# Start-up order of the stream DMAs, adaLN matmuls and S5 input tables, plus wider adaLN matmuls and a later take of the per-step adaLN vectors

A Trainium2 kernel in raw Bass, reviewed for correctness before it was run.

## The reference

~~~python
import math
import jax
import jax.numpy as jnp
from jax import lax
import numpy as np
D_MODEL = 1024
BATCH = 1
SEQ = 128
DEPTH = 1
DEC_BATCH = 1
DEC_SEQ = 512
PAST_LEN = 128
GRID_W = 64
RMS_EPS = 1e-6
S5_WIDTH = D_MODEL // 2
S5_GROUP = 16
S5_GROUPS = S5_WIDTH // S5_GROUP
S5_STATE = 64
HG_HEADS = 4
HG_DK = 128
HG_DV = (D_MODEL // 2) // HG_HEADS
HG_WIDTH = HG_HEADS * HG_DV
HG_KW = HG_HEADS * HG_DK
HG_CHUNK = 64
N_EXPERTS = 16
N_GROUPS = 4
EXPERTS_PER_GROUP = N_EXPERTS // N_GROUPS
TOP_K = 2
D_FF = D_MODEL
MOE_BLOCK = 128
IN_COLS = S5_WIDTH + 3 * HG_KW + 2 * HG_WIDTH + 2 * D_MODEL
IN_SPLITS = (S5_WIDTH, S5_WIDTH + HG_KW, S5_WIDTH + 2 * HG_KW, S5_WIDTH + 3 * HG_KW,
             S5_WIDTH + 3 * HG_KW + HG_WIDTH, S5_WIDTH + 3 * HG_KW + 2 * HG_WIDTH,
             S5_WIDTH + 3 * HG_KW + 2 * HG_WIDTH + D_MODEL)
kernel_name = 'hybrid_s5_hgrn2_moe_diffusion_step'
def rmsnorm(x, w):
    xf = x.astype(jnp.float32)
    y = xf * lax.rsqrt(jnp.mean(xf * xf, axis=-1, keepdims=True) + RMS_EPS)
    return y.astype(x.dtype) * w
def adaln(cvec, w_ada, b_ada):
    m = jax.nn.silu(cvec) @ w_ada + b_ada
    return jnp.split(m[:, None, :], 6, axis=-1)
def grid_pos_embed(rows, dtype):
    f32 = jnp.float32
    r = jnp.repeat(jnp.arange(rows, dtype=f32), GRID_W)
    col = jnp.tile(jnp.arange(GRID_W, dtype=f32), rows)
    quarter = D_MODEL // 4
    omega = 1.0 / (10000.0 ** (jnp.arange(quarter, dtype=f32) / quarter))
    def axis_embed(p):
        ang = p[:, None] * omega[None, :]
        return jnp.concatenate([jnp.sin(ang), jnp.cos(ang)], axis=-1)
    return jnp.concatenate([axis_embed(r), axis_embed(col)], axis=-1).astype(dtype)
def s5_scan(bu, lam_bar):
    a = jnp.broadcast_to(lam_bar, bu.shape)
    def combine(e1, e2):
        a1, b1 = e1
        a2, b2 = e2
        return a1 * a2, a2 * b1 + b2
    return lax.associative_scan(combine, (a, bu), axis=1)[1]
def s5_mixer(u, h0, lam_re, lam_im, log_step, b_re, b_im, c_re, c_im, s5_d, w_glu, b_glu):
    f32 = jnp.float32
    bsz, L, _ = u.shape
    uf = u.astype(f32).reshape(bsz, L, S5_GROUPS, S5_GROUP)
    uc = uf.astype(jnp.complex64)
    b_c = lax.complex(b_re.astype(f32), b_im.astype(f32))
    c_c = lax.complex(c_re.astype(f32), c_im.astype(f32))
    total = None
    finals = []
    for d in range(2):
        lam = lax.complex(jnp.minimum(lam_re[d].astype(f32), -1e-4), lam_im[d].astype(f32))
        step = jnp.exp(log_step[d].astype(f32))[:, None]
        lam_bar = jnp.exp(lam * step)
        b_bar = ((lam_bar - 1.0) / lam)[:, :, None] * b_c
        ud = uc if d == 0 else uc[:, ::-1]
        bu = jnp.einsum('blgc,gpc->blgp', ud, b_bar)
        if h0 is not None:
            bu = bu.at[:, 0].add(lam_bar * h0[:, d])
        st = s5_scan(bu, lam_bar)
        finals.append(st[:, -1])
        st = st if d == 0 else st[:, ::-1]
        total = st if total is None else total + st
    y = jnp.einsum('gcp,blgp->blgc', c_c, total).real + s5_d.astype(f32) * uf
    g = jax.nn.gelu(y.reshape(bsz, L, S5_WIDTH))
    out = g * jax.nn.sigmoid(g @ w_glu.astype(f32) + b_glu.astype(f32))
    return out.astype(u.dtype), jnp.stack(finals, axis=1)
def gla_chunked(q, k, v, logf, h0):
    bsz, L, H, _ = q.shape
    dv = v.shape[-1]
    n = L // HG_CHUNK
    def chunks(t):
        return t.reshape(bsz, n, HG_CHUNK, H, t.shape[-1]).transpose(1, 0, 3, 2, 4)
    tri = jnp.tril(jnp.ones((HG_CHUNK, HG_CHUNK), dtype=bool))[:, :, None]
    def step(S, blk):
        qb, kb, vb, gb = blk
        bcum = jnp.cumsum(gb, axis=2)
        rel = bcum[:, :, :, None, :] - bcum[:, :, None, :, :]
        decay = jnp.exp(jnp.where(tri, rel, -jnp.inf))
        att = jnp.einsum('bhtd,bhsd,bhtsd->bhts', qb, kb, decay)
        o = jnp.einsum('bhts,bhsv->bhtv', att, vb) + jnp.einsum('bhtd,bhdv->bhtv', qb * jnp.exp(bcum), S)
        btot = bcum[:, :, -1:]
        S = S * jnp.exp(btot[:, :, 0])[..., None] + jnp.einsum('bhsd,bhsv->bhdv', kb * jnp.exp(btot - bcum), vb)
        return S, o
    S, o = lax.scan(step, h0, (chunks(q), chunks(k), chunks(v), chunks(logf)))
    return o.transpose(1, 0, 3, 2, 4).reshape(bsz, L, H, dv), S
def hgrn2_mixer(q_in, f_fwd, f_bwd, i_in, g_out, h0, lb, norm_w):
    f32 = jnp.float32
    bsz, L, _ = q_in.shape
    q = jax.nn.silu(q_in.astype(f32).reshape(bsz, L, HG_HEADS, HG_DK)) * (HG_DK ** -0.5)
    v = i_in.astype(f32).reshape(bsz, L, HG_HEADS, HG_DV)
    total = None
    finals = []
    for d, f_raw in enumerate((f_fwd, f_bwd)):
        f = lb[d] + (1.0 - lb[d]) * jax.nn.sigmoid(f_raw.astype(f32))
        f = f.reshape(bsz, L, HG_HEADS, HG_DK)
        k, logf = 1.0 - f, jnp.log(f)
        args = (q, k, v, logf) if d == 0 else (q[:, ::-1], k[:, ::-1], v[:, ::-1], logf[:, ::-1])
        s0 = jnp.zeros((bsz, HG_HEADS, HG_DK, HG_DV), f32) if h0 is None else h0[:, d]
        o, S = gla_chunked(*args, s0)
        finals.append(S)
        o = o if d == 0 else o[:, ::-1]
        total = o if total is None else total + o
    o = total * lax.rsqrt(jnp.mean(total * total, axis=-1, keepdims=True) + RMS_EPS)
    o = o.reshape(bsz, L, HG_WIDTH) * norm_w.astype(f32) * jax.nn.silu(g_out.astype(f32))
    return o.astype(q_in.dtype), jnp.stack(finals, axis=1)
def moe_ffn(x, router_w, router_b, w_gate, w_up, w_down):
    f32 = jnp.float32
    n_tok, dm = x.shape
    scores = jax.nn.sigmoid(x.astype(f32) @ router_w.astype(f32))
    sel = (scores + router_b.astype(f32)).reshape(n_tok, N_GROUPS, EXPERTS_PER_GROUP)
    group_score = lax.top_k(sel, 2)[0].sum(-1)
    best = jnp.argmax(group_score, axis=-1)
    in_group = jnp.take_along_axis(sel, best[:, None, None], axis=1)[:, 0]
    _, local = lax.top_k(in_group, TOP_K)
    expert = best[:, None] * EXPERTS_PER_GROUP + local
    wts = jnp.take_along_axis(scores, expert, axis=1)
    wts = wts / jnp.sum(wts, axis=-1, keepdims=True)
    n_slots = n_tok * TOP_K
    flat_e = expert.reshape(-1)
    order = jnp.argsort(flat_e)
    e_sorted = flat_e[order]
    counts = jnp.zeros((N_EXPERTS,), jnp.int32).at[flat_e].add(1)
    padded = (counts + MOE_BLOCK - 1) // MOE_BLOCK * MOE_BLOCK
    pad_end = jnp.cumsum(padded)
    pad_start = pad_end - padded
    raw_start = jnp.cumsum(counts) - counts
    dest = pad_start[e_sorted] + jnp.arange(n_slots, dtype=jnp.int32) - raw_start[e_sorted]
    n_blocks = -(-n_slots // MOE_BLOCK) + N_EXPERTS
    tok = order // TOP_K
    xb = jnp.zeros((n_blocks * MOE_BLOCK, dm), x.dtype).at[dest].set(x[tok])
    blk_expert = jnp.minimum(
        jnp.searchsorted(pad_end, jnp.arange(n_blocks, dtype=jnp.int32) * MOE_BLOCK, side='right'),
        N_EXPERTS - 1)
    def expert_block(args):
        xe, e = args
        return (jax.nn.silu(xe @ w_gate[e]) * (xe @ w_up[e])) @ w_down[e]
    yb = lax.map(expert_block, (xb.reshape(n_blocks, MOE_BLOCK, dm), blk_expert)).reshape(-1, dm)
    y_slot = yb[dest] * wts.reshape(-1)[order][:, None].astype(x.dtype)
    return jax.ops.segment_sum(y_slot, tok, num_segments=n_tok)
def trunk_layer(x, cvec, s5_h0, hg_h0, lb, w_ada, b_ada, norm1_w, norm2_w, w_in,
                lam_re, lam_im, log_step, b_re, b_im, c_re, c_im, s5_d, w_glu, b_glu,
                hg_norm_w, w_br_s5, w_br_hg, w_out, router_w, router_b, w_gate, w_up, w_down):
    shift1, scale1, gate1, shift2, scale2, gate2 = adaln(cvec, w_ada, b_ada)
    h = rmsnorm(x, norm1_w) * (1.0 + scale1) + shift1
    u, q_in, f_fwd, f_bwd, i_in, g_out, gate_s5, gate_hg = jnp.split(h @ w_in, IN_SPLITS, axis=-1)
    y_s5, s5_fin = s5_mixer(u, s5_h0, lam_re, lam_im, log_step, b_re, b_im, c_re, c_im, s5_d, w_glu, b_glu)
    y_hg, hg_fin = hgrn2_mixer(q_in, f_fwd, f_bwd, i_in, g_out, hg_h0, lb, hg_norm_w)
    merged = jax.nn.sigmoid(gate_s5) * (y_s5 @ w_br_s5) + jax.nn.sigmoid(gate_hg) * (y_hg @ w_br_hg)
    x = x + gate1 * (merged @ w_out)
    h = rmsnorm(x, norm2_w) * (1.0 + scale2) + shift2
    bsz, L, _ = x.shape
    ffn = moe_ffn(h.reshape(bsz * L, D_MODEL), router_w, router_b, w_gate, w_up, w_down)
    x = x + gate2 * ffn.reshape(bsz, L, D_MODEL)
    return x, s5_fin, hg_fin
def setup_inputs(seed: int = 0) -> dict:
    key = jax.random.key(seed)
    ks = iter(jax.random.split(key, 40))
    f32 = jnp.float32
    def nrm(shape, scale):
        return scale * jax.random.normal(next(ks), shape, f32)
    G, P = S5_GROUPS, S5_STATE
    n_idx = jnp.arange(P, dtype=f32)
    return {
        'x_prompt': nrm((BATCH, SEQ, D_MODEL), 1.0),
        'x_sample': nrm((DEC_BATCH, DEC_SEQ, D_MODEL), 1.0),
        'state_s5_re': nrm((DEC_BATCH, DEPTH, 2, G, P), 0.3),
        'state_s5_im': nrm((DEC_BATCH, DEPTH, 2, G, P), 0.3),
        'state_hg': nrm((DEC_BATCH, DEPTH, 2, HG_HEADS, HG_DK, HG_DV), 0.3),
        'c': nrm((DEC_BATCH, D_MODEL), 1.0),
        'c_ctx': nrm((D_MODEL,), 1.0),
        'w_ada': nrm((DEPTH, D_MODEL, 6 * D_MODEL), 0.5 * D_MODEL ** -0.5),
        'b_ada': nrm((DEPTH, 6 * D_MODEL), 0.01),
        'norm1_w': 1.0 + nrm((DEPTH, D_MODEL), 0.01),
        'norm2_w': 1.0 + nrm((DEPTH, D_MODEL), 0.01),
        'w_in': nrm((DEPTH, D_MODEL, IN_COLS), D_MODEL ** -0.5),
        's5_lam_re': -0.5 + nrm((DEPTH, 2, G, P), 0.01),
        's5_lam_im': math.pi * n_idx + nrm((DEPTH, 2, G, P), 0.01),
        's5_log_step': jax.random.uniform(next(ks), (DEPTH, 2, G), f32, math.log(1e-3), math.log(1e-1)),
        's5_b_re': nrm((DEPTH, G, P, S5_GROUP), (2 * S5_GROUP) ** -0.5),
        's5_b_im': nrm((DEPTH, G, P, S5_GROUP), (2 * S5_GROUP) ** -0.5),
        's5_c_re': nrm((DEPTH, G, S5_GROUP, P), (2 * P) ** -0.5),
        's5_c_im': nrm((DEPTH, G, S5_GROUP, P), (2 * P) ** -0.5),
        's5_d': nrm((DEPTH, G, S5_GROUP), 0.5),
        's5_w_glu': nrm((DEPTH, S5_WIDTH, S5_WIDTH), S5_WIDTH ** -0.5),
        's5_b_glu': nrm((DEPTH, S5_WIDTH), 0.01),
        'hg_lb_logits': nrm((DEPTH, 2, HG_KW), 0.1),
        'hg_norm_w': 1.0 + nrm((DEPTH, HG_WIDTH), 0.01),
        'w_br_s5': nrm((DEPTH, S5_WIDTH, D_MODEL), S5_WIDTH ** -0.5),
        'w_br_hg': nrm((DEPTH, HG_WIDTH, D_MODEL), HG_WIDTH ** -0.5),
        'w_out': nrm((DEPTH, D_MODEL, D_MODEL), D_MODEL ** -0.5),
        'router_w': nrm((D_MODEL, N_EXPERTS), D_MODEL ** -0.5),
        'router_b': nrm((N_EXPERTS,), 0.01),
        'moe_w_gate': nrm((DEPTH, N_EXPERTS, D_MODEL, D_FF), D_MODEL ** -0.5),
        'moe_w_up': nrm((DEPTH, N_EXPERTS, D_MODEL, D_FF), D_MODEL ** -0.5),
        'moe_w_down': nrm((DEPTH, N_EXPERTS, D_FF, D_MODEL), D_FF ** -0.5),
        'norm_f_w': 1.0 + nrm((D_MODEL,), 0.01),
    }
def reference(x_prompt, x_sample, state_s5_re, state_s5_im, state_hg, c, c_ctx, w_ada, b_ada,
              norm1_w, norm2_w, w_in, s5_lam_re, s5_lam_im, s5_log_step, s5_b_re, s5_b_im,
              s5_c_re, s5_c_im, s5_d, s5_w_glu, s5_b_glu, hg_lb_logits, hg_norm_w, w_br_s5,
              w_br_hg, w_out, router_w, router_b, moe_w_gate, moe_w_up, moe_w_down, norm_f_w):
    f32 = jnp.float32
    probs = jax.nn.softmax(hg_lb_logits.astype(f32), axis=0)
    lower_bounds = jnp.cumsum(probs, axis=0) - probs[0]
    rows = x_sample.shape[1] // GRID_W
    xs = x_sample + grid_pos_embed(rows, x_sample.dtype)[None]
    xp = x_prompt
    new_s5, new_hg = [], []
    for l in range(DEPTH):
        lw = (lower_bounds[l], w_ada[l], b_ada[l], norm1_w[l], norm2_w[l], w_in[l],
              s5_lam_re[l], s5_lam_im[l], s5_log_step[l], s5_b_re[l], s5_b_im[l], s5_c_re[l], s5_c_im[l],
              s5_d[l], s5_w_glu[l], s5_b_glu[l], hg_norm_w[l], w_br_s5[l], w_br_hg[l], w_out[l],
              router_w, router_b, moe_w_gate[l], moe_w_up[l], moe_w_down[l])
        xp, s5_fin, hg_fin = trunk_layer(xp, c_ctx[None], None, None, *lw)
        new_s5.append(s5_fin)
        new_hg.append(hg_fin)
        s5_h0 = lax.complex(state_s5_re[:, l].astype(f32), state_s5_im[:, l].astype(f32))
        xs, _, _ = trunk_layer(xs, c, s5_h0, state_hg[:, l].astype(f32), *lw)
    y_prompt = rmsnorm(xp, norm_f_w)
    y_sample = rmsnorm(xs, norm_f_w)
    s5_all = jnp.stack(new_s5, axis=1)
    new_state_s5_re = s5_all.real.astype(state_s5_re.dtype)
    new_state_s5_im = s5_all.imag.astype(state_s5_im.dtype)
    new_state_hg = jnp.stack(new_hg, axis=1).astype(state_hg.dtype)
    return (y_prompt, y_sample, new_state_s5_re, new_state_s5_im, new_state_hg)
_drawn_inputs = setup_inputs
def setup_inputs(seed=0):
    import zlib
    import numpy as np
    out = dict(_drawn_inputs(seed))
    spreads = {}
    factors = {'state_s5_re': 4.221,
     'state_s5_im': 3.894,
     'state_hg': 25.378,
     'b_ada': 2.894,
     'norm1_w': 5.432,
     'norm2_w': 3.853,
     's5_lam_re': 23.486,
     's5_c_re': 4.122,
     's5_c_im': 4.676,
     's5_w_glu': 3.43,
     's5_b_glu': 8.0,
     'hg_norm_w': 8.0,
     'norm_f_w': 29.385}
    for name, (base, spread) in spreads.items():
        noise = np.random.default_rng([zlib.crc32(name.encode()), seed]).standard_normal(out[name].shape)
        drawn = base * np.exp(spread * noise) if base else spread * noise
        out[name] = jnp.asarray(drawn.astype(out[name].dtype))
    for name, factor in factors.items():
        out[name] = (out[name] * factor).astype(out[name].dtype)
    return out
~~~

## The kernel before

This version passed the check below.

Parts that the change does not touch are left out, as marked.

~~~python
import numpy as np
import concourse.bass as bass
from concourse import mybir
from contextlib import ExitStack
F32 = mybir.dt.float32
I32 = mybir.dt.int32
U8 = mybir.dt.uint8
ALU = mybir.AluOpType
ACT = mybir.ActivationFunctionType
AX = mybir.AxisListType
P = 128
D = 1024
KD = D // P
SAMPLE = 512
PROMPT = 128
TOK = SAMPLE + PROMPT
HALF = TOK // 2
CH = TOK // P
SCH = SAMPLE // P
EPS = 1e-6
BLK = 8
NB = TOK // BLK
SB = SAMPLE // BLK
PB = PROMPT // BLK
GROUPS, STATE, GC = 32, 64, 16
PAIRS = GROUPS // 2
SLOT = 2 * 2 * PAIRS
KW = (2 * BLK - 1) * GC
TWO_PI = 6.283185307179586
MAGIC = 12582912.0
HEADS = 4
LEVELS = 7
TINY = 2.0 ** -60
EXPERTS, EGROUPS, EPG = 16, 4, 4
OVER = 9
NBLK = EXPERTS + OVER
DFF = 1024
KF = DFF // P
T_ADA1, T_U, T_Q, T_FF, T_FB, T_V, T_ADA2, T_GLU, T_ADA3, T_G, T_MERGE = 0, 16, 20, 24, 28, 32, 36, 46, 48, 70, 74
TILES = T_MERGE + 3 * KD
RING = 6
ADA_MID = T_GLU - T_ADA2
SMALL = {}
# ... lines 44 to 50 left out
SMALL_COLS = _at
CONST = {"ident": (0, 128), "ones": (128, 128), "before": (256, 128), "reset_f": (384, 640), "reset_b": (1024, 640),
         "lower": (1664, 16), "eps": (1680, 1)}
CONST_COLS = 1696
def hybrid_step(nc, x_t, x_rows, pos_rows, small, const, masks, stream, w_out, norm_f, hg_state, router_w,
                w_gate, w_up, w_down, y_rows, s5_new, hg_new):
    ctx = ExitStack()
    with ctx:
        def sem(name):
            return ctx.enter_context(nc.semaphore(name))
# ... lines 61 to 171 left out
        ps = ctx.enter_context(nc.psum_tensor("ps", [P, 8, 512], F32))
# ... lines 173 to 175 left out
        def pair_flat(job):
            n = job % 3
            return ps[:, 2 * n:2 * n + 2, :]
        def bank(job):
            return ps[:, 6 + job % 2, :]
        u_dram = nc.dram_tensor("u_scratch", [4, P, BLK, NB], F32, kind="Internal").ap()
        g_dram = nc.dram_tensor("g_scratch", [GROUPS, GC, BLK, NB], F32, kind="Internal").ap()
        x_sorted = nc.dram_tensor("x_sorted", [(NBLK + 1) * P, D], F32, kind="Internal").ap()
        y_sorted = nc.dram_tensor("y_sorted", [NBLK * P, D], F32, kind="Internal").ap()
        small_in = sem("small_in")
        x_in = sem("x_in")
        const_in = sem("const_in")
        masks_in = sem("masks_in")
        tile_in = [sem(f"tile_in{s}") for s in range(RING)]
        tile_used = sem("tile_used")
# ... lines 191 to 230 left out
        got_in = [sem(f"got_in{s}") for s in range(CH)]
        c_ready = sem("c_ready")
        step_ready = sem("step_ready")
        lb_sub = sem("lb_sub")
# ... lines 235 to 269 left out
        A = {}
# ... lines 271 to 276 left out
        V = {}
        for name, count in (("ada1", 1), ("k", 4), ("ada2", 1), ("kv", 8), ("diag", 5), ("node", 14 * (CH + 1)), ("o", 5),
                            ("br", 32), ("row", 16), ("wo", 10), ("prefix", 1)):
            V[name] = n
            n += count
        def par(name):
            a, m = SMALL[name]
            return sm[:, a:a + m]
        def con(name):
            a, m = CONST[name]
            return cst[:, a:a + m]
        def bc(ap, axis, m):
            shape = list(ap.shape)
            return ap.unsqueeze(axis).broadcast_to(tuple(shape[:axis] + [m] + shape[axis:]))
        ident, ones = con("ident"), con("ones")
        START = 36
        STEPS = [(d, l) for d in range(2) for l in range(LEVELS)]
        ADA_AT = [16 + ADA_MID + (32 - ADA_MID) * s // len(STEPS) for s in range(len(STEPS) + 1)]
        block = ctx.enter_context(nc.Block())
        @block.sync
        def _(sp):
            sp.dma_start(sm[:, :], small).then_inc(small_in, 16)
            sp.dma_start(x_tt[:, :, :], x_t).then_inc(x_in, 16)
            sp.dma_start(cst[:, :], const).then_inc(const_in, 16)
            sp.dma_start(mask_f[:, :, :], masks).then_inc(masks_in, 16)
            for s in range(RING):
                sp.dma_start(ring[:, s, :, :], stream[s, :, :, :]).then_inc(tile_in[s], 16)
            with sp.Fori(1, TILES // RING) as i:
                for s in range(RING):
                    sp.wait_ge(tile_used, i * RING + (s - RING + 1))
                    sp.dma_start(ring[:, s, :, :], stream[bass.ds(i * RING + s, 1), :, :, :]
                                 .rearrange("a p k c -> p (a k) c")).then_inc(tile_in[s], 16)
            for t in range(TILES // RING * RING, TILES):
                sp.wait_ge(tile_used, t - RING + 1)
                sp.dma_start(ring[:, t % RING, :, :], stream[t, :, :, :]).then_inc(tile_in[t % RING], 16)
            sp.wait_ge(y_hg_ready, CH)
            sp.dma_start(wo[:, :, :], w_out).then_inc(wo_in, 16)
            sp.wait_ge(hg_out, 32)
            for c in range(2):
                sp.dma_start(xp[:, c, 0, :], x_rows[c, :, :]).then_inc(xp_in[c], 16)
                sp.dma_start(xp[:, c, 1, :], pos_rows[c, :, :]).then_inc(xp_in[c], 16)
            sp.wait_ge(tile_used, TILES)
            sp.dma_start(nf_row[:, :], norm_f[0:1, :].partition_broadcast(P)).then_inc(norm_f_in, 16)
            for c in range(2, CH):
                sp.wait_ge(x2_ready, c - 1)
                sp.dma_start(xp[:, c % 2, 0, :], x_rows[c, :, :]).then_inc(xp_in[c % 2], 16)
                if c < SCH:
                    sp.dma_start(xp[:, c % 2, 1, :], pos_rows[c, :, :]).then_inc(xp_in[c % 2], 16)
            sp.wait_ge(h2_ready, CH)
# ... lines 326 to 357 left out
        def _(pool):
            steps = [0]
            def done(ins):
                steps[0] += 1
                ins.then_inc(pool_step, 1)
                pool.wait_ge(pool_step, steps[0])
            pool.wait_ge(masks_in, 16)
            nc.gpsimd.tensor_copy(mask[:, :, :], mask_f[:, :, :]).then_inc(mask_ready, 1)
            pool.wait_ge(mask_ready, 1)
            pool.wait_ge(act_took, A["u"] + 4)
# ... lines 368 to 380 left out
            for d in range(2):
                table = pw if d == 0 else pwr
                c_re = bc(par("c_re").rearrange("p (g c) -> p g c", c=GC), 2, BLK + 1)
                c_im = bc(par("c_im").rearrange("p (g c) -> p g c", c=GC), 2, BLK + 1)
                p_re = bc(table[:, :, 0, d * PAIRS:(d + 1) * PAIRS].rearrange("p n g -> p g n"), 3, GC)
                p_im = bc(table[:, :, 1, d * PAIRS:(d + 1) * PAIRS].rearrange("p n g -> p g n"), 3, GC)
                t = tmp[:, 0:PAIRS * (BLK + 1) * GC].rearrange("p (g n c) -> p g n c", g=PAIRS, c=GC)
                m_re, m_im = m_lhs[:, d, 0, :, :, :], m_lhs[:, d, 1, :, :, :]
# ... lines 389 to 445 left out
        def _(act):
            eps = con("eps")
            act.wait_ge(small_in, 16)
            nc.scalar.activation(csil[:, :, :], par("cvec").rearrange("p (k v) -> p k v", v=2), ACT.Silu)\
                .then_inc(c_ready, 1)
            nc.scalar.activation(lt[:, 2, :], par("log_step"), ACT.Exp).then_inc(step_ready, 1)
            act.wait_ge(lb_sub, 1)
            nc.scalar.activation(lb[:, :], lb[:, :], ACT.Exp).then_inc(lb_exp, 1)
            act.wait_ge(x_ready, 1)
            nc.scalar.activation(x_sq[:, :, :], x_tt[:, :, :], ACT.Square).then_inc(sq_ready, 1)
            act.wait_ge(angle_ready, 1)
            nc.scalar.activation(lt[:, 3, :], lt[:, 8, :], ACT.Exp)
            nc.scalar.activation(lt[:, 6, :], lt[:, 4, :], ACT.Sin)
            nc.scalar.activation(lt[:, 7, :], lt[:, 4, :], ACT.Sin, scale=0.5).then_inc(sin_ready, 1)
            act.wait_ge(const_in, 16)
            act.wait_ge(for_act, A["ss1"] + 1)
            nc.scalar.activation(rms[:, :, :], pair(A["ss1"]), ACT.Sqrt, scale=1.0 / D, bias=eps)\
# ... lines 463 to 536 left out
            for d in range(2):
                act.wait_ge(e_sub, 17 + d)
                nc.scalar.activation(ex[:, :, :], (ff if d == 0 else fb)[:, :, :], ACT.Exp).then_inc(e_exp, 1)
            act.wait_ge(node_ready, len(STEPS))
            for m in range(4):
                take(A["g"] + m, halves(g_hg[:, m, :]), ACT.Silu)
# ... lines 543 to 597 left out
        def _(dve):
# ... lines 599 to 611 left out
            def pos_add():
                xs = x_tt[:, :, 0:SAMPLE].rearrange("p k (r c) -> p k r c", c=64)
                row = bc(par("pos_row").rearrange("p (k r) -> p k r", r=8), 3, 64)
                col = bc(par("pos_col").rearrange("p (k c) -> p k c", c=64), 2, 8)
                for k in range(4):
                    vec.tensor_tensor(xs[:, k, :, :], xs[:, k, :, :], row[:, k, :, :], ALU.add)
# ... lines 618 to 634 left out
            vec.tensor_tensor(lb[:, :], par("lb_logits"), par("lb_logits"), ALU.subtract).then_inc(lb_sub, 1)
            dve.wait_ge(x_in, 16)
            pos_add()
            lr, step, mag, ang, kk, sn, sh, tt, den, fr, fi = (lt[:, j, :] for j in (0, 2, 3, 4, 5, 6, 7, 8, 9, 10, 11))
# ... lines 639 to 694 left out
            for d in range(2):
                f_re = bc(fr[:, d * PAIRS:(d + 1) * PAIRS], 2, GC)
                f_im = bc(fi[:, d * PAIRS:(d + 1) * PAIRS], 2, GC)
                o_re = bbar[:, 0, d, 0:PAIRS * GC].rearrange("p (g c) -> p g c", c=GC)
                o_im = bbar[:, 1, d, 0:PAIRS * GC].rearrange("p (g c) -> p g c", c=GC)
                note(vec.tensor_tensor(o_re, f_re, b_re, ALU.mult))
                done(vec.tensor_tensor(t256, f_im, b_im, ALU.mult))
                done(vec.tensor_tensor(o_re, o_re, t256, ALU.subtract))
                note(vec.tensor_tensor(o_im, f_re, b_im, ALU.mult))
                done(vec.tensor_tensor(t256, f_im, b_re, ALU.mult))
                done(vec.tensor_tensor(o_im, o_im, t256, ALU.add))
            def input_matrices(d):
                table = pwr[:, 1:BLK + 1, :, :] if d == 0 else pw[:, 0:BLK, :, :]
                p_re = bc(table[:, :, 0, d * PAIRS:(d + 1) * PAIRS].rearrange("p n g -> p g n"), 3, GC)
                p_im = bc(table[:, :, 1, d * PAIRS:(d + 1) * PAIRS].rearrange("p n g -> p g n"), 3, GC)
                bb_re = bc(bbar[:, 0, d, 0:PAIRS * GC].rearrange("p (g c) -> p g c", c=GC), 2, BLK)
                bb_im = bc(bbar[:, 1, d, 0:PAIRS * GC].rearrange("p (g c) -> p g c", c=GC), 2, BLK)
                t = tmp[:, 0:PAIRS * BLK * GC].rearrange("p (g n c) -> p g n c", g=PAIRS, c=GC)
                g_re, g_im = gpre[d][:, 0, :, :, :], gpre[d][:, 1, :, :, :]
                note(vec.tensor_tensor(g_re, p_re, bb_re, ALU.mult))
                done(vec.tensor_tensor(t, p_im, bb_im, ALU.mult))
                done(vec.tensor_tensor(g_re, g_re, t, ALU.subtract))
                note(vec.tensor_tensor(g_im, p_re, bb_im, ALU.mult))
                done(vec.tensor_tensor(t, p_im, bb_re, ALU.mult))
                vec.tensor_tensor(g_im, g_im, t, ALU.add).then_inc(gpre_ready, 1)
            input_matrices(0)
            dve.wait_ge(act_took, A["ss1"] + 1)
            done(vec.reciprocal(rms[:, :, :], rms[:, :, :]))
            rstd = rms[:, :, :].rearrange("p a t -> p (a t)")
            note(vec.tensor_tensor(x_tt[:, :, :], x_tt[:, :, :], bc(rstd, 1, KD), ALU.mult))
            def vectors(job, j0, count):
                dve.wait_ge(for_dve, job + 1)
                bias = bc(par("b_ada")[:, j0:j0 + count], 2, 2)
                src = bank(job)[:, 0:2 * count].rearrange("p (j v) -> p j v", v=2)
                took(vec.tensor_tensor(mod[:, j0:j0 + count, :], src, bias, ALU.add), job)
            vectors(V["ada1"], 0, 16)
            done(vec.scalar_tensor_tensor(scale1[:, :, :], mod[:, 8:16, :], 1.0, bc(par("norm1"), 2, 2), ALU.add,
                                          ALU.mult))
            for k in range(KD):
                for cv, (lo, hi) in enumerate(((0, SAMPLE), (SAMPLE, TOK))):
                    last = vec.tensor_scalar(h_t[:, k, lo:hi], x_tt[:, k, lo:hi], scale1[:, k, cv:cv + 1],
                                             mod[:, k, cv:cv + 1], ALU.mult, ALU.add)
            last.then_inc(h_ready, 1)
            dve.wait_ge(h_ready, 1)
            input_matrices(1)
            done(vec.tensor_tensor(dmat[:, :, :], bc(par("s5_d"), 2, GC), bc(par("id16"), 1, 8), ALU.mult))
            dve.wait_ge(act_took, A["q"] + 4)
            note(vec.tensor_scalar(q[:, :, :], q[:, :, :], float(P) ** -0.5, None, ALU.mult))
            dve.wait_ge(for_act, A["gt"] + 8)
            note(vec.tensor_copy(xh[:, 0, :], par("h0")))
            done(vec.memset(xh[:, SB, :], 0.0))
            dve.wait_ge(act_took, A["x"] + 8)
            for i in range(SB - 1):
                two = i < PB
                h_in = xh[:, i:i + SB + 1:SB, :] if two else xh[:, i:i + 1, :]
                h_out = xh[:, i + 1:i + SB + 2:SB, :] if two else xh[:, i + 1:i + 2, :]
                m = 2 if two else 1
                t1, t2 = sc1[:, 0:m, :], sc2[:, 0:m, :]
                note(vec.tensor_tensor(t1, h_in, bc(arep[:, :], 1, m), ALU.mult))
                for a in range(m):
                    swapped = h_in[:, a, :].rearrange("p (d r g) -> p d r g", d=2, r=2)[:, :, ::-1, :]
                    note(vec.tensor_tensor(t2[:, a, :].rearrange("p (d r g) -> p d r g", d=2, r=2), swapped,
                                           aimp[:, :].rearrange("p (d r g) -> p d r g", d=2, r=2), ALU.mult))
                dve.wait_ge(dve_step, steps[0] - m)
                note(vec.tensor_tensor(t1, t1, h_out, ALU.add))
                settle()
                done(vec.tensor_tensor(h_out, t1, t2, ALU.add))
            vec.nop().then_inc(scan_done, 1)
            for n in range(4):
                job = V["k"] + n
                dve.wait_ge(for_dve, job + 1)
                src = bank(job).rearrange("p (j d c) -> p j d c", j=2, d=2)
                cols = kc[:, 4 * (n // 2) + n % 2:4 * (n // 2) + n % 2 + 3:2, :]
                note(vec.tensor_copy(cols[:, :, 0:P], src[:, :, 1, :]))
# ... lines 769 to 780 left out
            settle()
            vectors(V["ada2"], 16, ADA_MID)
            dve.wait_ge(for_act, A["y"] + 4)
            dve.wait_ge(const_in, 16)
            for d in range(2):
                f_all, k_all = (ff, kf) if d == 0 else (fb, kb)
# ... lines 787 to 817 left out
            for n in range(8):
# ... lines 819 to 821 left out
                dve.wait_ge(for_dve, job + 1)
                src = bank(job).rearrange("p (h v) -> p h v", h=HEADS)
                if c == SCH:
                    last = vec.tensor_copy(st[:, d, SCH, :, :], src)
# ... lines 826 to 832 left out
            dve.wait_ge(for_act, A["kt"] + 10)
            vec.tensor_tensor(node_x[1][:, :, :], kf[:, :, :], kb[:, :, :], ALU.add).then_inc(diag_ready, 1)
            def take_diag():
                for c in range(CH):
                    job = V["diag"] + c
                    dve.wait_ge(for_dve, job + 1)
                    took(vec.tensor_tensor(att[:, c, :, :], bank(job).rearrange("p (h t) -> p h t", h=HEADS),
                                           bc(ident, 1, HEADS), ALU.mult), job)
            def take_nodes(s):
                d, l = STEPS[s]
                dve.wait_ge(mask_ready, 1)
                half = (P // 2) >> l
                side = 1 - d
                def queries(ap):
                    return ap.rearrange("p (h n w c) -> p h n w c", h=HEADS, w=2, c=half)[:, :, :, side, :]
                for c in range(CH):
                    job = V["node"] + s * (CH + 1) + c
                    dve.wait_ge(for_dve, job + 1)
                    of = mask[:, d * LEVELS + l, :].rearrange("p (n w c) -> p n w c", w=2, c=half)[:, :, side, :]
                    vec.copy_predicated(queries(att[:, c, :, :].rearrange("p h t -> p (h t)")), bc(of, 1, HEADS),
                                        queries(bank(job))).then_inc(dve_took, 1)
                vectors(V["node"] + s * (CH + 1) + CH, ADA_AT[s], ADA_AT[s + 1] - ADA_AT[s])
            for s, (d, l) in enumerate(STEPS):
                half = (P // 2) >> l
                f_all, k_all = (ff, kf) if d == 0 else (fb, kb)
                def nodes(t):
                    return t[:, :, :].rearrange("p h t -> p (h t)").rearrange("p (n w c) -> p n w c", w=2, c=half)
                b, e, x, kv, qv = nodes(f_all), nodes(ex), nodes(node_x[s % 2]), nodes(k_all), nodes(q)
                n = HEADS * TOK // (2 * half)
                left, right = b[:, :, 0, :], b[:, :, 1, :]
                mid = (left[:, :, half - 1:half] if d == 0 else right[:, :, 0:1]).broadcast_to((P, n, half))
                one = vec.tensor_tensor(e[:, :, 0, :], mid, left, ALU.subtract) if d == 0 else \
                    vec.tensor_tensor(e[:, :, 0, :], left, mid, ALU.subtract)
                note(one)
                two = vec.tensor_tensor(e[:, :, 1, :], right, mid, ALU.subtract) if d == 0 else \
                    vec.tensor_tensor(e[:, :, 1, :], mid, right, ALU.subtract)
                two.then_inc(e_sub, 1)
                if s == 0:
                    take_diag()
                else:
                    take_nodes(s - 1)
                dve.wait_ge(e_exp, 3 + s)
                note(vec.tensor_tensor(x[:, :, 0, :], (kv if d == 0 else qv)[:, :, 0, :], e[:, :, 0, :], ALU.mult))
                vec.tensor_tensor(x[:, :, 1, :], (qv if d == 0 else kv)[:, :, 1, :], e[:, :, 1, :], ALU.mult)\
                    .then_inc(node_ready, 1)
                dve.wait_ge(node_ready, s + 1)
            vec.nop().then_inc(e_sub, 1)
            take_nodes(len(STEPS) - 1)
            dve.wait_ge(dve_took, V["node"] + (CH + 1) * len(STEPS))
            note(vec.scalar_tensor_tensor(scale2[:, :, :], mod[:, 32:40, :], 1.0, bc(par("norm2"), 2, 2), ALU.add,
                                          ALU.mult))
            vec.nop().then_inc(att_ready, 1)
            for d in range(2):
                dve.wait_ge(e_exp, 17 + d)
                vec.tensor_tensor(node_x[d][:, :, :], q[:, :, :], ex[:, :, :], ALU.mult).then_inc(qd_ready, 1)
                dve.wait_ge(qd_ready, d + 1)
                if d == 0:
                    vec.nop().then_inc(e_sub, 1)
            dve.wait_ge(act_took, A["g"] + 4)
            def finish(c):
                dve.wait_ge(act_took, A["oss"] + c + 1)
                done(vec.reciprocal(orms[:, :, :], orms[:, :, :]))
                done(vec.tensor_tensor(o_sb[:, c % 2, :, :], o_sb[:, c % 2, :, :], orms[:, :, :], ALU.mult))
                for h in range(HEADS):
                    last = vec.scalar_tensor_tensor(y_hg[:, h, c * P:(c + 1) * P], o_sb[:, c % 2, h, :],
                                                    par("hg_norm")[:, h:h + 1], g_hg[:, h, c * P:(c + 1) * P],
                                                    ALU.mult, ALU.mult)
                last.then_inc(y_hg_ready, 1)
                dve.wait_ge(y_hg_ready, c + 1)
            for c in range(CH):
                job = V["o"] + c
                dve.wait_ge(for_dve, job + 1)
                took(vec.tensor_copy(o_sb[:, c % 2, :, :], bank(job).rearrange("p (h t) -> p h t", h=HEADS)), job)
                if c >= 1:
                    finish(c - 1)
            finish(CH - 1)
            for m in range(KD):
                for w in range(2):
                    dve.wait_ge(act_took, A["gate"] + 2 * m + w + 1)
                    for a in range(2):
                        job = V["br"] + 4 * m + 2 * w + a
                        dve.wait_ge(for_dve, job + 1)
                        out = mtmp[:, a, :] if w == 0 else merged[:, m, a * HALF:(a + 1) * HALF]
                        took(vec.tensor_tensor(out, bank(job)[:, 0:HALF], gates[:, m % 2, w, a, :], ALU.mult), job)
                vec.tensor_tensor(merged[:, m, :], merged[:, m, :], mtmp[:, :, :].rearrange("p a t -> p (a t)"),
                                  ALU.add).then_inc(merged_ready, 1)
                dve.wait_ge(merged_ready, m + 1)
            ROWS = ((g1_row, mod[:, 16:24, :]), (a2_row, scale2[:, :, :]), (b2_row, mod[:, 24:32, :]),
                    (g2_row, mod[:, 40:48, :]))
            def make_diag(n):
                src = ROWS[n // 4][1][:, 4 * (n % 2):4 * (n % 2) + 4, n // 2 % 2]
                vec.tensor_tensor(diag[:, n % 2, :].rearrange("p (k t) -> p k t", k=4), bc(ident, 1, 4), bc(src, 2, P),
                                  ALU.mult).then_inc(row_diag, 1)
            dve.wait_ge(tile_used, TILES)
            make_diag(0)
            for n in range(16):
# ... lines 929 to 931 left out
                dve.wait_ge(for_dve, job + 1)
                took(vec.tensor_copy(ROWS[n // 4][0][:, n // 2 % 2, 512 * (n % 2):512 * (n % 2) + 512], bank(job)),
                     job)
            for c in range(CH):
# ... lines 936 to 939 left out
                for half in range(2):
                    job = V["wo"] + 2 * c + half
                    cols = slice(512 * half, 512 * half + 512)
                    dve.wait_ge(for_dve, job + 1)
                    took(vec.tensor_tensor(x2[:, c, cols], bank(job), g1_row[:, cv, cols], ALU.mult), job)
                vec.tensor_tensor(x2[:, c, :], x2[:, c, :], xp[:, c % 2, 0, :], ALU.add).then_inc(x2_ready, 1)
                if c >= 1:
# ... lines 947 to 955 left out
            def ranks(out, vals, groups):
# ... lines 957 to 960 left out
                done(vec.tensor_tensor(c2, other, own, ALU.is_equal))
                done(vec.tensor_tensor(c2, c2, bc(lower, 1, groups), ALU.mult))
                done(vec.tensor_tensor(c1, c1, c2, ALU.add))
                done(vec.tensor_reduce(out, c1, AX.X, ALU.add))
            dve.wait_ge(act_took, A["logit"] + 1)
            done(vec.tensor_tensor(tile3(N_SEL), tile3(N_SC), bc(par("router_b"), 1, CH), ALU.add))
            sel = rt[:, N_SEL, :].rearrange("p (g j) -> p g j", j=EPG)
            ranks(rt[:, N_RANK, :].rearrange("p (g j) -> p g j", j=EPG), sel, CH * EGROUPS)
# ... lines 969 to 974 left out
            vec.tensor_tensor(rt[:, N_M, :].rearrange("p (g j) -> p g j", j=EPG),
                              rt[:, N_RANK, :].rearrange("p (g j) -> p g j", j=EPG), bc(rt[:, N_GR, 0:20], 2, EPG),
                              ALU.mult).then_inc(sel_ready, 1)
            dve.wait_ge(sel_ready, 1)
            done(vec.tensor_tensor(rt[:, N_W, :], rt[:, N_SC, :], rt[:, N_M, :], ALU.mult))
            done(vec.tensor_reduce(rt[:, N_D5, 0:5], tile3(N_W), AX.X, ALU.add))
            done(vec.reciprocal(rt[:, N_D5, 0:5], rt[:, N_D5, 0:5]))
            done(vec.tensor_tensor(tile3(N_W), tile3(N_W), bc(rt[:, N_D5, 0:5], 2, EXPERTS), ALU.mult))
            job = V["prefix"]
            dve.wait_ge(for_dve, job + 1)
            pre = bank(job)
            note(vec.tensor_copy(rt[:, N_T2, :], pre[:, 80:160]))
            took(vec.tensor_copy(rt[:, N_POS, :], pre[:, 0:80]), job)
# ... lines 988 to 1003 left out
            done(vec.tensor_tensor(after, inc, par("count")[:, 1:EXPERTS + 1], ALU.add))
            done(vec.scalar_tensor_tensor(tile3(N_ROW), bc(start, 1, CH), float(P), tile3(N_POS), ALU.mult, ALU.add))
            big = float(1 << 20)
            done(vec.tensor_scalar(rt[:, N_T1, :], rt[:, N_M, :], -big, big, ALU.mult, ALU.add))
# ... lines 1008 to 1011 left out
            for j, n in enumerate((N_A, N_B)):
                done(vec.tensor_tensor(tile3(n), tile3(n), bc(rt[:, N_D5, 5 * j:5 * j + 5], 2, EXPERTS), ALU.is_equal))
                done(vec.tensor_tensor(rt[:, n, :], rt[:, n, :], rt[:, N_W, :], ALU.mult))
                done(vec.tensor_reduce(rt[:, N_GS, 20 + 5 * j:25 + 5 * j], tile3(n), AX.X, ALU.add))
            note(vec.tensor_copy(rint[:, 26:36], rt[:, N_D5, 0:10]))
            own = bc(par("count")[:, 0:NBLK], 2, EXPERTS)
            r1 = rcmp[:, :, :].rearrange("p a n -> p (a n)")[:, 0:NBLK * EXPERTS].rearrange("p (j e) -> p j e", j=NBLK)
            done(vec.tensor_tensor(r1, own, bc(after, 1, NBLK), ALU.is_ge))
            done(vec.tensor_reduce(rt[:, N_T1, 0:NBLK], r1, AX.X, ALU.add))
            note(vec.tensor_copy(rint[:, 0:NBLK], rt[:, N_T1, 0:NBLK]))
# ... lines 1022 to 1048 left out
        def _(pe):
            mm = nc.tensor.matmul
            def act_bank(job):
                if job >= 3:
# ... lines 1053 to 1057 left out
            def free_tiles(n=1):
                owed[0] += n
            def first(ins):
                if owed[0]:
                    ins.then_inc(tile_used, owed[0])
                    owed[0] = 0
            def tile(t):
                pe.wait_ge(tile_in[t % RING], 16 * (t // RING + 1))
                return ring[:, t % RING, :, :]
            def project(job, t, used=1):
                act_bank(job)
                w = tile(t)
                for k in range(KD):
                    for a in range(2):
                        last = mm(pair(job)[:, a, :], w[:, k, :], h_t[:, k, a * HALF:(a + 1) * HALF],
                                  start=(k == 0), stop=(k == KD - 1))
                        if k == 0 and a == 0:
                            first(last)
                last.then_inc(for_act, 1)
                free_tiles(used)
            def vectors(job, t0, count):
                dve_bank(job)
                for j in range(count):
                    w = tile(t0 + j)
                    for k in range(KD):
                        last = mm(bank(job)[:, 2 * j:2 * j + 2], w[:, k, :], csil[:, k, :], start=(k == 0),
                                  stop=(k == KD - 1))
                        if k == 0:
                            first(last)
                    free_tiles()
                last.then_inc(for_dve, 1)
            def head_squares(c):
                job = A["oss"] + c
                pe.wait_ge(osq_ready, c + 1)
                act_bank(job)
                nc.tensor.matmul(pair_flat(job)[:, 0, :], ones, o_sq[:, :, :].rearrange("p h t -> p (h t)"), start=True,
                                 stop=True).then_inc(for_act, 1)
            pe.wait_ge(const_in, 16)
            pe.wait_ge(sq_ready, 1)
            for k in range(KD):
                for a in range(2):
                    last = mm(pair(A["ss1"])[:, a, :], ones, x_sq[:, k, a * HALF:(a + 1) * HALF], start=(k == 0),
                              stop=(k == KD - 1))
            last.then_inc(for_act, 1)
            pe.wait_ge(c_ready, 1)
            vectors(V["ada1"], T_ADA1, 16)
            pe.wait_ge(h_ready, 1)
            for m in range(4):
                project(A["u"] + m, T_U + m)
            for m in range(4):
                project(A["q"] + m, T_Q + m)
            for n in range(8):
                d, ri, half = n // 4, n // 2 % 2, n % 2
                job = A["gt"] + n
                pe.wait_ge(gpre_ready, d + 1)
                act_bank(job)
                for i in range(8):
                    last = nc.tensor.transpose(pair_flat(job)[:, i // 4, (i % 4) * P:(i % 4) * P + P],
                                               gpre[d][:, ri, 8 * half + i, :, :].rearrange("p s c -> p (s c)"), ident)
                last.then_inc(for_act, 1)
            pe.wait_ge(u_loaded, 16 * BLK)
            pe.wait_ge(act_took, A["gt"] + 8)
            for n in range(8):
                d, ri, half = n // 4, n // 2 % 2, n % 2
                job = A["x"] + n
                act_bank(job)
                for i in range(8):
                    pr = 8 * half + i
                    for g2 in range(2):
                        last = mm(pair(job)[g2 * STATE:(g2 + 1) * STATE, i // 4, (i % 4) * NB:(i % 4 + 1) * NB],
                                  gt[:, d, ri, pr, g2 * STATE:(g2 + 1) * STATE], uf[:, 2 * pr + g2, :], start=True,
                                  stop=True)
# ... lines 1130 to 1137 left out
            for c in range(CH):
                job = A["v"] + c
                act_bank(job)
                for m in range(4):
                    for k in range(KD):
                        last = mm(pair_flat(job)[:, 0, m * P:(m + 1) * P], h_t[:, k, c * P:(c + 1) * P],
                                  ring[:, slots[m], k, :], start=(k == 0), stop=(k == KD - 1))
                        if k == 0:
                            first(last)
                last.then_inc(for_act, 1)
            free_tiles(4)
            pe.wait_ge(m_ready, 2)
            for n in range(4):
# ... lines 1151 to 1153 left out
                for jj in range(2):
                    j = 4 * (n // 2) + 2 * jj + g2
                    rows = slice(g2 * STATE, (g2 + 1) * STATE)
                    for d in range(2):
                        for r in range(4):
                            pr = 4 * (j // 2) + r
                            for ri in range(2):
                                last = mm(bank(job)[32 * r:32 * r + 32, (2 * jj + d) * P:(2 * jj + d + 1) * P],
                                          bbar[rows, ri, d, pr * GC:pr * GC + 32],
                                          m_lhs[rows, d, ri, pr, d:d + BLK, :].rearrange("p t c -> p (t c)"),
                                          start=(ri == 0), stop=(ri == 1))
                                if ri == 0:
                                    first(last)
                last.then_inc(for_dve, 1)
            vectors(V["ada2"], T_ADA2, ADA_MID)
            pe.wait_ge(w_loaded_act, 16 * 24)
            pe.wait_ge(w_loaded, 16 * 8)
            pe.wait_ge(scan_done, 1)
            for n in range(4):
                job = A["y"] + n
                act_bank(job)
                for gg in range(8):
                    pr, g2 = 4 * n + gg % 4, gg // 4
                    r, j = pr % 4, 2 * (pr // 4) + g2
                    last = mm(pair(job)[:, g2, (gg % 4) * NB:(gg % 4 + 1) * NB], wt[:, r, j, :], uf[:, 2 * pr + g2, :],
                              start=(gg % 4 == 0), stop=False, skip_group_check=True)
                    if gg == 0:
                        first(last)
                for gg in range(8):
                    pr, g2 = 4 * n + gg % 4, gg // 4
                    rows = slice(g2 * STATE, (g2 + 1) * STATE)
                    out = pair(job)[:, g2, (gg % 4) * NB:(gg % 4 + 1) * NB]
                    for ri in range(2):
                        for d in range(2):
                            lhs = m_lhs[rows, d, ri, pr, 1 - d:1 - d + BLK, :].rearrange("p t c -> p (t c)")
                            col = d * 32 + ri * PAIRS + pr
                            if d == 0:
                                mm(out, lhs, xh[rows, 0:NB, col], start=False, stop=False, skip_group_check=True)
                            else:
                                mm(out[:, 0:SB], lhs, xh[rows, SB - 1::-1, col], start=False, stop=False,
                                   skip_group_check=True)
                                last = mm(out[:, SB:NB], lhs, xh[rows, NB - 1:SB - 1:-1, col], start=False,
                                          stop=(ri == 1), skip_group_check=True)
                last.then_inc(for_act, 1)
            pe.wait_ge(g_loaded, 16)
            for m in range(4):
# ... lines 1200 to 1202 left out
                for k in range(4):
                    for a in range(2):
                        last = mm(pair(job)[:, a, :], w[:, 4 * (m % 2) + k, :], g_t[:, k, a * HALF:(a + 1) * HALF],
                                  start=(k == 0), stop=(k == 3))
                        if k == 0 and a == 0:
                            first(last)
                last.then_inc(for_act, 1)
                free_tiles(m % 2)
            for d in range(2):
                pe.wait_ge(kd_ready, d + 1)
                for c in range(CH):
                    job = A["kt"] + d * CH + c
                    act_bank(job)
                    for h in range(HEADS):
                        last = nc.tensor.transpose(pair_flat(job)[:, 0, h * P:(h + 1) * P],
                                                   node_x[d][:, h, c * P:(c + 1) * P], ident)
                        if h == 0:
                            first(last)
                    last.then_inc(for_act, 1)
                pe.wait_ge(act_took, A["kt"] + (d + 1) * CH)
# ... lines 1223 to 1291 left out
            for n in range(16):
                job = V["row"] + n
                pe.wait_ge(row_diag, n + 1)
                dve_bank(job)
                mm(bank(job), ones, diag[:, n % 2, :], start=True, stop=True).then_inc(for_dve, 1)
            pe.wait_ge(wo_in, 16)
            pe.wait_ge(merged_ready, KD)
# ... lines 1299 to 1326 left out
            mm(bank(job)[:, 0:80], con("before"), rt[:, 5, :], start=True, stop=True)
            mm(bank(job)[:, 80:160], ones, rt[:, 5, :], start=True, stop=True).then_inc(for_dve, 1)
            pe.wait_ge(route_ready, 1)
            blocks = pe.value_load(rint[0:1, 25:26], min_val=EXPERTS, max_val=NBLK)
# ... lines 1331 to 1388 left out
def _positions():
# ... lines 1390 to 1396 left out
    full = np.concatenate([np.repeat(row, grid_w, axis=0), np.tile(col, (SAMPLE // grid_w, 1))], axis=-1)
    return row, col, full
def kernel(**inputs):
# ... lines 1400 to 1437 left out
    fill("id16", np.tile(np.concatenate([np.eye(GC), np.zeros((GC, GC))]), (4, 1)))
# ... lines 1439 to 1468 left out
    for name, x in ins.items():
        x = np.ascontiguousarray(x)
        arrays["in_" + name] = x
        args.append(nc.dram_tensor("in_" + name, x.shape, mybir.dt.from_np(x.dtype), kind="ExternalInput").ap())
    for name, shape in outs.items():
        args.append(nc.dram_tensor("out_" + name, shape, F32, kind="ExternalOutput").ap())
# ... lines 1475 to 1482 left out
~~~

## The change

The change shortens the start of the kernel and the HGRN2 node loop. The first stream tiles are fetched before x and the constants, so the adaLN matmuls run on TensorE ahead of the sum of squares. VectorE leaves both S5 input tables until the normalised h is out. The adaLN matmuls stream 64 repeated columns so that the array does more work per weight load. In the node loop, VectorE publishes the next node operands before it takes the adaLN vectors of the previous step.

~~~diff
--- before.py
+++ after.py
@@ -295,13 +295,14 @@
         block = ctx.enter_context(nc.Block())
         @block.sync
         def _(sp):
             sp.dma_start(sm[:, :], small).then_inc(small_in, 16)
-            sp.dma_start(x_tt[:, :, :], x_t).then_inc(x_in, 16)
-            sp.dma_start(cst[:, :], const).then_inc(const_in, 16)
-            sp.dma_start(mask_f[:, :, :], masks).then_inc(masks_in, 16)
             for s in range(RING):
                 sp.dma_start(ring[:, s, :, :], stream[s, :, :, :]).then_inc(tile_in[s], 16)
+                if s == 1:
+                    sp.dma_start(x_tt[:, :, :], x_t).then_inc(x_in, 16)
+                    sp.dma_start(cst[:, :], const).then_inc(const_in, 16)
+            sp.dma_start(mask_f[:, :, :], masks).then_inc(masks_in, 16)
             with sp.Fori(1, TILES // RING) as i:
                 for s in range(RING):
                     sp.wait_ge(tile_used, i * RING + (s - RING + 1))
                     sp.dma_start(ring[:, s, :, :], stream[bass.ds(i * RING + s, 1), :, :, :]
@@ -716,9 +717,8 @@
                 done(vec.tensor_tensor(g_re, g_re, t, ALU.subtract))
                 note(vec.tensor_tensor(g_im, p_re, bb_im, ALU.mult))
                 done(vec.tensor_tensor(t, p_im, bb_re, ALU.mult))
                 vec.tensor_tensor(g_im, g_im, t, ALU.add).then_inc(gpre_ready, 1)
-            input_matrices(0)
             dve.wait_ge(act_took, A["ss1"] + 1)
             done(vec.reciprocal(rms[:, :, :], rms[:, :, :]))
             rstd = rms[:, :, :].rearrange("p a t -> p (a t)")
             note(vec.tensor_tensor(x_tt[:, :, :], x_tt[:, :, :], bc(rstd, 1, KD), ALU.mult))
@@ -735,8 +735,9 @@
                     last = vec.tensor_scalar(h_t[:, k, lo:hi], x_tt[:, k, lo:hi], scale1[:, k, cv:cv + 1],
                                              mod[:, k, cv:cv + 1], ALU.mult, ALU.add)
             last.then_inc(h_ready, 1)
             dve.wait_ge(h_ready, 1)
+            input_matrices(0)
             input_matrices(1)
             done(vec.tensor_tensor(dmat[:, :, :], bc(par("s5_d"), 2, GC), bc(par("id16"), 1, 8), ALU.mult))
             dve.wait_ge(act_took, A["q"] + 4)
             note(vec.tensor_scalar(q[:, :, :], q[:, :, :], float(P) ** -0.5, None, ALU.mult))
@@ -850,8 +851,9 @@
                     dve.wait_ge(for_dve, job + 1)
                     of = mask[:, d * LEVELS + l, :].rearrange("p (n w c) -> p n w c", w=2, c=half)[:, :, side, :]
                     vec.copy_predicated(queries(att[:, c, :, :].rearrange("p h t -> p (h t)")), bc(of, 1, HEADS),
                                         queries(bank(job))).then_inc(dve_took, 1)
+            def take_vectors(s):
                 vectors(V["node"] + s * (CH + 1) + CH, ADA_AT[s], ADA_AT[s + 1] - ADA_AT[s])
             for s, (d, l) in enumerate(STEPS):
                 half = (P // 2) >> l
                 f_all, k_all = (ff, kf) if d == 0 else (fb, kb)
@@ -875,10 +877,13 @@
                 note(vec.tensor_tensor(x[:, :, 0, :], (kv if d == 0 else qv)[:, :, 0, :], e[:, :, 0, :], ALU.mult))
                 vec.tensor_tensor(x[:, :, 1, :], (qv if d == 0 else kv)[:, :, 1, :], e[:, :, 1, :], ALU.mult)\
                     .then_inc(node_ready, 1)
                 dve.wait_ge(node_ready, s + 1)
+                if s > 0:
+                    take_vectors(s - 1)
             vec.nop().then_inc(e_sub, 1)
             take_nodes(len(STEPS) - 1)
+            take_vectors(len(STEPS) - 1)
             dve.wait_ge(dve_took, V["node"] + (CH + 1) * len(STEPS))
             note(vec.scalar_tensor_tensor(scale2[:, :, :], mod[:, 32:40, :], 1.0, bc(par("norm2"), 2, 2), ALU.add,
                                           ALU.mult))
             vec.nop().then_inc(att_ready, 1)
@@ -1079,10 +1084,10 @@
                 dve_bank(job)
                 for j in range(count):
                     w = tile(t0 + j)
                     for k in range(KD):
-                        last = mm(bank(job)[:, 2 * j:2 * j + 2], w[:, k, :], csil[:, k, :], start=(k == 0),
-                                  stop=(k == KD - 1))
+                        last = mm(bank(job)[:, 2 * j:2 * j + 64], w[:, k, :], bc(csil[:, k, :], 1, 32),
+                                  start=(k == 0), stop=(k == KD - 1))
                         if k == 0:
                             first(last)
                     free_tiles()
                 last.then_inc(for_dve, 1)
@@ -1091,17 +1096,19 @@
                 pe.wait_ge(osq_ready, c + 1)
                 act_bank(job)
                 nc.tensor.matmul(pair_flat(job)[:, 0, :], ones, o_sq[:, :, :].rearrange("p h t -> p (h t)"), start=True,
                                  stop=True).then_inc(for_act, 1)
+            pe.wait_ge(c_ready, 1)
+            vectors(V["ada1"], T_ADA1, 16)
             pe.wait_ge(const_in, 16)
             pe.wait_ge(sq_ready, 1)
             for k in range(KD):
                 for a in range(2):
                     last = mm(pair(A["ss1"])[:, a, :], ones, x_sq[:, k, a * HALF:(a + 1) * HALF], start=(k == 0),
                               stop=(k == KD - 1))
+                    if k == 0 and a == 0:
+                        first(last)
             last.then_inc(for_act, 1)
-            pe.wait_ge(c_ready, 1)
-            vectors(V["ada1"], T_ADA1, 16)
             pe.wait_ge(h_ready, 1)
             for m in range(4):
                 project(A["u"] + m, T_U + m)
             for m in range(4):
~~~

## The check

The check is the build for the chip, then a run in the instruction-level simulator with its race detector on. The run must end, and the outputs must be finite and agree with the reference within bounds. The ways it can end:

A. it passes
B. a data race: two accesses to the same memory (SBUF, PSUM or DRAM) that nothing orders, a PSUM bank conflict among them
C. a semaphore race: a wait that different increments can meet, or an increment or clear that is not ordered with a wait and can change what the wait sees
D. deadlock or hang: instructions wait on each other for ever, whether the build finds the cycle, the simulator stops, or the run times out
E. NaN or inf turns up in an output or on the way
F. wrong values: finite, but they differ from the reference by more than the check allows
G. a read of memory that was never written or still holds another tile's data, or an access out of bounds
H. the build refuses the kernel: no space, an operand or instruction that the hardware rules do not allow, or a check of the builder such as low-precision accumulation
I. the chip stops the program with an error

## The review, before the run

**Stream and DMA order.** Tiles 0 and 1, then x, const, tiles 2 to 5, then masks are all issued before the first `tile_used` wait, so nothing new blocks. Every consumer still waits on its own semaphore (`x_in`, `const_in`, `masks_in`, `tile_in[s]`). Safe.

**PE order.** `vectors(V["ada1"], T_ADA1, 16)` needs only `c_ready` and the ring. ACT raises `c_ready` in its first instruction, after `small_in`. The credit owed for tile 15 now goes out on the first sum-of-squares matmul through `first(last)`. That matmul follows every read of tile 15, and the total is unchanged. It is not the instruction that carries `for_act`. ss1 uses banks 0 and 1 and ada1 uses bank 6 or 7, so they do not meet.

**Wider matmul.** `bc(csil[:, k, :], 1, 32)` is [128, 32, 2], which matches 64 output columns in count. The last j is 15, so the columns end at 94 of 512. Group j writes columns 2j to 2j+63, and group j+1 starts at 2j+2, so columns 2j and 2j+1 keep their finished sums. Each `start` clears the bits of the bank but not its data, then sets the bits of its own 64 columns, so k = 1 to 7 accumulate correctly. Column parity keeps v in place. Two doubts remain: whether the builder accepts a 3-D moving operand against a 2-D output, and whether a `start` over columns just written by PE is tolerated. PE writes in order, so the second risk looks small.

**Node loop.** The order of `dve_took` is still five nodes then one vector per step, with `take_vectors(12)` before `take_nodes(13)` and `take_vectors(13)` last. With J the first node job of a step, vector job J+5 needs job J+3 taken, which `take_nodes` has done. PE's job J+7 needs J+5 taken, and DVE takes it without needing anything later from PE. There is no cycle. `node_x[s % 2]` is rewritten only after the node jobs of step s-1 are taken, so PE has finished step s-2. The final `dve_took` wait covers `mod` before `scale2`.

**Input tables.** `gpre[0]` is still filled before PE waits for `gpre_ready`, and both calls keep their order. `pw`, `pwr` and `bbar` stay live for later users. GpSimd also uses `tmp`; its wait is in omitted lines, but the second call sits where it did and still finishes last.

**Least trusted place: `input_matrices(0)` directly followed by `input_matrices(1)`.** Both use the same scratch, `t = tmp[:, 0:PAIRS * BLK * GC]`, 2048 floats. The first call ends with `vec.tensor_tensor(g_im, g_im, t, ALU.add).then_inc(gpre_ready, 1)`, which reads `t`, and VectorE does not wait for it.

The second call issues `note(... g_re ...)`, also without a wait, and then `done(vec.tensor_tensor(t, p_im, bb_im, ALU.mult))`, which overwrites all of `t`. The wait in that `done` comes after the overwrite has been issued. No wait therefore separates the read from the write.

In the old order, `done(vec.reciprocal(...))`, the `took` in `vectors` and `dve.wait_ge(h_ready, 1)` all lay between the two calls. They ordered the pair by accident. All of them now come before the first call.

The rest of the kernel treats a same-engine write after read as needing a wait. `dve.wait_ge(node_ready, s + 1)` protects `ex`, `dve.wait_ge(merged_ready, m + 1)` protects `mtmp`, and `dve.wait_ge(y_hg_ready, c + 1)` protects `o_sb`. Inside the function, the first read of `t` is wrapped in `done` before `t` is reused. The seam between the two calls is the one reuse visible here without such a wait. A strict race detector should report VectorE against VectorE on `tmp`. The values would probably still be right, because the engine runs in order.

A: 0.36, B: 0.50, C: 0.01, D: 0.03, E: 0.01, F: 0.03, G: 0.01, H: 0.04, I: 0.01

Forecast: B

## The result

The version failed with a data race.

~~~text
RaceCondition: Single-core race (core 0)
WRITE(tmp_78) without proper synchronization with prior op READ(tmp_78) which is DVE instruction #127, but this WRITE is only synchronized with DVE instructions through #126.
Prior Instruction I-1255 : DVE TensorTensor wait:S[dve_step]>=99 out=[dt.float32@g_pre0_85_set+2048:[[4096, 128], [1, 2048]]] in=[dt.float32@g_pre0_85_set+2048:[[4096, 128], [1, 2048]], dt.float32@tmp_78_set:[[2560, 128], [1, 2048]]] op=AluOpType.add  update:S[gpre_ready]++1
Current Instruction I-1257 : DVE TensorTensor out=[dt.float32@tmp_78_set:[[2560, 128], [1, 2048]]] in=[dt.float32@powers_59_set+48:[[576, 128], [1, 16], [64, 8], [0, 16]], dt.float32@b_bar_61_set+816:[[1088, 128], [16, 16], [0, 8], [1, 16]]] op=AluOpType.mult  update:S[dve_step]++1
~~~

## The repair

A later version passed the same check. Against the failing version:

~~~diff
--- before.py
+++ after.py
@@ -731,18 +731,19 @@
             done(vec.scalar_tensor_tensor(scale1[:, :, :], mod[:, 8:16, :], 1.0, bc(par("norm1"), 2, 2), ALU.add,
                                           ALU.mult))
             for k in range(KD):
                 for cv, (lo, hi) in enumerate(((0, SAMPLE), (SAMPLE, TOK))):
                     last = vec.tensor_scalar(h_t[:, k, lo:hi], x_tt[:, k, lo:hi], scale1[:, k, cv:cv + 1],
                                              mod[:, k, cv:cv + 1], ALU.mult, ALU.add)
             last.then_inc(h_ready, 1)
             dve.wait_ge(h_ready, 1)
             input_matrices(0)
+            dve.wait_ge(gpre_ready, 1)
             input_matrices(1)
             done(vec.tensor_tensor(dmat[:, :, :], bc(par("s5_d"), 2, GC), bc(par("id16"), 1, 8), ALU.mult))
             dve.wait_ge(act_took, A["q"] + 4)
             note(vec.tensor_scalar(q[:, :, :], q[:, :, :], float(P) ** -0.5, None, ALU.mult))
             dve.wait_ge(for_act, A["gt"] + 8)
             note(vec.tensor_copy(xh[:, 0, :], par("h0")))
             done(vec.memset(xh[:, SB, :], 0.0))
             dve.wait_ge(act_took, A["x"] + 8)
             for i in range(SB - 1):
~~~

## Why

The fault is the seam between two calls that now stand next to each other: `input_matrices(0)` and `input_matrices(1)`. Both use the same scratch, `t = tmp[:, 0:PAIRS * BLK * GC]`, which is 16 * 8 * 16 = 2048 floats.

The first call ends with `vec.tensor_tensor(g_im, g_im, t, ALU.add).then_inc(gpre_ready, 1)`. This reads `t` and raises `gpre_ready`, but VectorE does not wait for that semaphore. PE does, with `pe.wait_ge(gpre_ready, d + 1)`.

The second call first issues `note(vec.tensor_tensor(g_re, p_re, bb_re, ALU.mult))`, which does not touch `tmp`. It then issues `done(vec.tensor_tensor(t, p_im, bb_im, ALU.mult))`, which overwrites all of `t`.

The message fits this pair exactly. The prior instruction I-1255 is an `add` into `g_pre0` at offset 2048, the imaginary half of the table for d = 0. It reads 2048 elements of `tmp` and updates `gpre_ready`.

The current instruction I-1257 multiplies `powers_59_set+48` by `b_bar_61_set+816`. For d = 1 and the imaginary part, the power offset is 32 + 16 = 48. The `b_bar` row is 1088 = 4 * 272, so its offset is 544 + 272 = 816. I-1257 is therefore the first write of `t` in the second call.

I-1255 waits for `dve_step` at 99, the wait that follows the previous `done`, which wrote `t`. That synchronises VectorE through #126. The reader, #127, raises only `gpre_ready`, and nothing on VectorE waits for it before I-1257. I-1257 itself shows no wait. Its own `done` waits after the write has been issued, so it cannot help.

Within one call, `done(vec.tensor_tensor(g_re, g_re, t, ALU.subtract))` closes the same hazard before `t` is written again. In the passing version the two calls were far apart. `done(vec.reciprocal(rms[:, :, :], rms[:, :, :]))` was the next VectorE computation after the first call, and waiting on that later VectorE instruction covered the add. `dve.wait_ge(h_ready, 1)` stood before the second call too. The move placed both of these before the first call, so neither can order its last read.

The repair is one line, `dve.wait_ge(gpre_ready, 1)`, between the two calls. In the lines shown, only the last add of `input_matrices` raises `gpre_ready`, and the second call's add is issued after this wait. So the value 1 can come only from #127. VectorE is then ordered after the read before it issues any later write to `tmp`. This is a real ordering edge, not a way of silencing the check. The waits on PE are unaffected, because `wait_ge` consumes nothing.

The rest of the repair diff is context. The DMA order, the early ada1 matmuls, the 64-column matmul and `take_vectors` are unchanged in the version that passed, so none of them causes this failure.

The failing run stopped at the race. It does not show whether its outputs would have agreed with the reference.

## On a chip

Probably only the checker objects. The later write comes from the same in-order engine, and a full `g_re` multiply stands in the code between the read and the write. The Trainium skill's page "VectorE: DVE Perf Modes" reports stale results for a read directly after a write, gone with one intervening VectorE instruction; it measures no write after a read, and no chip run is shown.

## The review in hindsight

The review was right, and the deciding step was to look at what had stood between the two calls before the move. It followed the one shared buffer across the seam, saw that the last reader of `t` raises `gpre_ready` without a VectorE wait, and saw that "The wait in that `done` comes after the overwrite has been issued."

It also noted that the old separation had "ordered the pair by accident", which is why code that had passed could fail without any edit to `input_matrices` itself. The tool named the same read, the same write and the same missing edge.

It gave B only 0.50 and A 0.36, and noted that the values would probably still be right because the engine runs in order. The waits it listed on `node_ready`, `merged_ready` and `y_hg_ready`, all raised and waited for by VectorE itself, were good evidence that the check demands such edges, and could have carried more weight.

## What to carry to other kernels

When a helper that uses shared scratch is moved, look at its last reader and at the first writer of whatever now follows. A wait that used to lie between them may have been the only order. A completion that only another engine waits for does not by itself order VectorE's own next write: the race detector wants a wait or an explicit drain there even on one in-order engine. Here a wait on the semaphore that the last reader already raises closed the gap with no new increment; elsewhere, check that no other increment can meet that wait and that no other reader of the scratch is left outside it.
